# Small-parameter loads, bias-table expansion, low-part key operand and softmax-weight scratch layout in the hybrid attention and RWKV kernel

A Trainium2 kernel in Tile, reviewed for correctness before it was run.

## The reference

~~~python
import math
import jax, jax.numpy as jnp
from jax import lax
import numpy as np
D_MODEL = 1024
BATCH = 1
SEQ = 1024
DEPTH = 1
HEAD_DIM = 64
ATTN_HEADS_PER_GROUP = 8
DILATED_GROUPS = ((128, 1), (512, 4), (2048, 16))
N_GROUPS = 3
ATTN_WIDTH = ATTN_HEADS_PER_GROUP * HEAD_DIM
N_ATTN_HEADS = N_GROUPS * ATTN_HEADS_PER_GROUP
QBLOCK = 128
N_BUCKETS = 32
MAX_DISTANCE = 2048
RWKV_HEADS = 8
RWKV_HEAD_SIZE = 64
RWKV_WIDTH = RWKV_HEADS * RWKV_HEAD_SIZE
DECAY_LORA = 64
AAA_LORA = 64
GN_EPS = 64e-5
RMS_EPS = 1e-6
QKV_COLS = 3 * N_GROUPS * ATTN_WIDTH
OFF_ATTN_GATE = QKV_COLS
OFF_RWKV = OFF_ATTN_GATE + ATTN_WIDTH
RWKV_SHIFT_COLS = 3 * RWKV_WIDTH + DECAY_LORA + AAA_LORA
OFF_RWKV_GATE = OFF_RWKV + RWKV_SHIFT_COLS
OFF_MERGE = OFF_RWKV_GATE + RWKV_WIDTH
IN_COLS = OFF_MERGE + 2 * D_MODEL
kernel_name = "hybrid_dilated_attn_rwkv7_gated_merge"
def rms_norm(x, g):
    xf = x.astype(jnp.float32)
    y = xf * lax.rsqrt(jnp.mean(xf * xf, axis=-1, keepdims=True) + RMS_EPS) * g.astype(jnp.float32)
    return y.astype(x.dtype)
def t5_causal_bucket(dist):
    d = np.maximum(np.asarray(dist), 0)
    max_exact = N_BUCKETS // 2
    ratio = np.log(np.maximum(d, 1).astype(np.float32) / max_exact) / np.float32(math.log(MAX_DISTANCE / max_exact))
    large = max_exact + (ratio * (N_BUCKETS - max_exact)).astype(np.int32)
    large = np.minimum(large, N_BUCKETS - 1)
    return np.where(d < max_exact, d, large).astype(np.int32)
def dilated_group_attention(q, k, v, bias_table_g, window, dilation):
    B, S, H, Dh = q.shape
    L = S // dilation
    steps = window // dilation
    nb = -(-L // QBLOCK)
    Lp = nb * QBLOCK
    def to_blocks(t):
        t = t.reshape(B, L, dilation, H, Dh).transpose(0, 2, 3, 1, 4)
        t = jnp.pad(t, ((0, 0), (0, 0), (0, 0), (0, Lp - L), (0, 0)))
        return t.reshape(B, dilation, H, nb, QBLOCK, Dh)
    def with_prev(t):
        prev = jnp.pad(t, ((0, 0), (0, 0), (0, 0), (1, 0), (0, 0), (0, 0)))[:, :, :, :-1]
        return jnp.concatenate([prev, t], axis=4)
    qb = to_blocks(q)
    kb = with_prev(to_blocks(k))
    vb = with_prev(to_blocks(v))
    qi = np.arange(QBLOCK)[:, None] + QBLOCK
    ki = np.arange(2 * QBLOCK)[None, :]
    rel = qi - ki
    band = (rel >= 0) & (rel <= steps)
    has_prev = (np.arange(nb)[:, None, None] > 0) | (ki >= QBLOCK)[None]
    valid = band[None] & has_prev
    bucket = t5_causal_bucket(np.maximum(rel, 0) * dilation)
    bias = bias_table_g.astype(jnp.float32)[bucket].transpose(2, 0, 1)
    scale = 1.0 / math.sqrt(Dh)
    logits = jnp.einsum('bdhnqc,bdhnkc->bdhnqk', qb, kb) * scale + bias[None, None, :, None]
    logits = jnp.where(valid, logits, -jnp.inf)
    m = jnp.max(logits, axis=-1)
    p = jnp.exp(logits - m[..., None])
    s = jnp.sum(p, axis=-1)
    num = jnp.einsum('bdhnqk,bdhnkc->bdhnqc', p, vb)
    def unblock(t):
        C = t.shape[-1]
        t = t.reshape(B, dilation, H, Lp, C)[:, :, :, :L]
        return t.transpose(0, 3, 1, 2, 4).reshape(B, S, H, C)
    return unblock(num), unblock(s[..., None])[..., 0], unblock(m[..., None])[..., 0]
def rwkv7_scan(r, decay, k, v, a_in, b_in):
    B, S, H, N = r.shape
    xs = tuple(t.transpose(1, 0, 2, 3) for t in (r, decay, k, v, a_in, b_in))
    def step(state, inp):
        r_t, w_t, k_t, v_t, a_t, b_t = inp
        sa = jnp.einsum('bhvk,bhk->bhv', state, a_t)
        state = (state * w_t[:, :, None, :] + sa[..., None] * b_t[:, :, None, :]
                 + v_t[..., None] * k_t[:, :, None, :])
        y = jnp.einsum('bhvk,bhk->bhv', state, r_t)
        return state, y
    s0 = jnp.zeros((B, H, N, N), jnp.float32)
    _, ys = lax.scan(step, s0, xs)
    return ys.transpose(1, 0, 2, 3)
def setup_inputs(seed: int = 0) -> dict:
    key = jax.random.key(seed)
    ks = jax.random.split(key, 20)
    f32 = jnp.float32
    nrm = lambda k, shape: jax.random.normal(k, shape, f32)
    L = DEPTH
    return {
        "x": nrm(ks[0], (BATCH, SEQ, D_MODEL)),
        "pre_norm_gain": 1.0 + 0.05 * nrm(ks[1], (L, D_MODEL)),
        "w_in": nrm(ks[2], (L, D_MODEL, IN_COLS)) * D_MODEL ** -0.5,
        "rel_bias": 0.5 * nrm(ks[3], (N_BUCKETS, N_ATTN_HEADS)),
        "rwkv_shift_mix": jax.random.uniform(ks[4], (L, RWKV_SHIFT_COLS), f32),
        "rwkv_w0": jax.random.uniform(ks[5], (L, RWKV_WIDTH), f32, -6.0, 1.0),
        "rwkv_w_up": nrm(ks[6], (L, DECAY_LORA, RWKV_WIDTH)) * 0.5 * DECAY_LORA ** -0.5,
        "rwkv_a0": 0.5 * nrm(ks[7], (L, RWKV_WIDTH)),
        "rwkv_a_up": nrm(ks[8], (L, AAA_LORA, RWKV_WIDTH)) * 0.5 * AAA_LORA ** -0.5,
        "rwkv_k_k": 0.85 + 0.05 * nrm(ks[9], (L, RWKV_WIDTH)),
        "rwkv_k_a": 1.0 + 0.05 * nrm(ks[10], (L, RWKV_WIDTH)),
        "rwkv_r_k": 0.1 * nrm(ks[11], (L, RWKV_HEADS, RWKV_HEAD_SIZE)),
        "rwkv_ln_w": 1.0 + 0.05 * nrm(ks[12], (L, RWKV_WIDTH)),
        "rwkv_ln_b": 0.01 * nrm(ks[13], (L, RWKV_WIDTH)),
        "w_up_attn": nrm(ks[14], (L, ATTN_WIDTH, D_MODEL)) * ATTN_WIDTH ** -0.5,
        "w_up_rwkv": nrm(ks[15], (L, RWKV_WIDTH, D_MODEL)) * RWKV_WIDTH ** -0.5,
        "w_out": nrm(ks[16], (L, D_MODEL, D_MODEL)) * D_MODEL ** -0.5,
        "post_norm_gain": 1.0 + 0.05 * nrm(ks[17], (L, D_MODEL)),
    }
def reference(x, pre_norm_gain, w_in, rel_bias, rwkv_shift_mix, rwkv_w0, rwkv_w_up,
              rwkv_a0, rwkv_a_up, rwkv_k_k, rwkv_k_a, rwkv_r_k, rwkv_ln_w, rwkv_ln_b,
              w_up_attn, w_up_rwkv, w_out, post_norm_gain):
    B, S, D = x.shape
    f32 = jnp.float32
    for l in range(DEPTH):
        h = rms_norm(x, pre_norm_gain[l])
        proj = h @ w_in[l]
        qkv = proj[..., :QKV_COLS].astype(f32).reshape(
            B, S, 3, N_GROUPS, ATTN_HEADS_PER_GROUP, HEAD_DIM)
        nums, dens, maxes = [], [], []
        for g, (window, dilation) in enumerate(DILATED_GROUPS):
            table_g = rel_bias[:, g * ATTN_HEADS_PER_GROUP:(g + 1) * ATTN_HEADS_PER_GROUP]
            num, den, mx = dilated_group_attention(
                qkv[:, :, 0, g], qkv[:, :, 1, g], qkv[:, :, 2, g], table_g, window, dilation)
            nums.append(num); dens.append(den); maxes.append(mx)
        m_all = jnp.max(jnp.stack(maxes), axis=0)
        wts = [jnp.exp(mx - m_all) for mx in maxes]
        num_tot = sum(w[..., None] * n for w, n in zip(wts, nums))
        den_tot = sum(w * d for w, d in zip(wts, dens))
        o_attn = (num_tot / den_tot[..., None]).reshape(B, S, ATTN_WIDTH).astype(x.dtype)
        z_attn = proj[..., OFF_ATTN_GATE:OFF_RWKV]
        y_attn = (o_attn * jax.nn.silu(z_attn)) @ w_up_attn[l]
        pr = proj[..., OFF_RWKV:OFF_RWKV_GATE].astype(f32)
        pr_prev = jnp.pad(pr, ((0, 0), (1, 0), (0, 0)))[:, :-1]
        pr = pr + (pr_prev - pr) * rwkv_shift_mix[l].astype(f32)
        r = pr[..., :RWKV_WIDTH]
        k = pr[..., RWKV_WIDTH:2 * RWKV_WIDTH]
        v = pr[..., 2 * RWKV_WIDTH:3 * RWKV_WIDTH]
        w_low = pr[..., 3 * RWKV_WIDTH:3 * RWKV_WIDTH + DECAY_LORA]
        a_low = pr[..., 3 * RWKV_WIDTH + DECAY_LORA:]
        w_log = -jax.nn.softplus(-(rwkv_w0[l].astype(f32) + jnp.tanh(w_low) @ rwkv_w_up[l].astype(f32))) - 0.5
        decay = jnp.exp(-jnp.exp(w_log))
        a = jax.nn.sigmoid(rwkv_a0[l].astype(f32) + a_low @ rwkv_a_up[l].astype(f32))
        hs = (B, S, RWKV_HEADS, RWKV_HEAD_SIZE)
        kk = (k * rwkv_k_k[l].astype(f32)).reshape(hs)
        kk = kk / jnp.maximum(jnp.linalg.norm(kk, axis=-1, keepdims=True), 1e-12)
        k = k * (1.0 + (a - 1.0) * rwkv_k_a[l].astype(f32))
        r4, k4, v4 = r.reshape(hs), k.reshape(hs), v.reshape(hs)
        y = rwkv7_scan(r4, decay.reshape(hs), k4, v4, -kk, kk * a.reshape(hs))
        mu = jnp.mean(y, axis=-1, keepdims=True)
        var = jnp.mean(jnp.square(y - mu), axis=-1, keepdims=True)
        y = ((y - mu) * lax.rsqrt(var + GN_EPS)).reshape(B, S, RWKV_WIDTH)
        y = y * rwkv_ln_w[l].astype(f32) + rwkv_ln_b[l].astype(f32)
        bonus = jnp.sum(r4 * k4 * rwkv_r_k[l].astype(f32), axis=-1, keepdims=True) * v4
        o_rwkv = (y + bonus.reshape(B, S, RWKV_WIDTH)).astype(x.dtype)
        z_rwkv = proj[..., OFF_RWKV_GATE:OFF_MERGE]
        y_rwkv = (o_rwkv * jax.nn.silu(z_rwkv)) @ w_up_rwkv[l]
        g_attn = proj[..., OFF_MERGE:OFF_MERGE + D_MODEL]
        g_rwkv = proj[..., OFF_MERGE + D_MODEL:]
        merged = jax.nn.sigmoid(g_attn) * y_attn + jax.nn.sigmoid(g_rwkv) * y_rwkv
        out = merged @ w_out[l]
        x = x + rms_norm(out, post_norm_gain[l])
    return x
_drawn_inputs = setup_inputs
def setup_inputs(seed=0):
    import zlib
    import numpy as np
    out = dict(_drawn_inputs(seed))
    spreads = {}
    factors = {'rwkv_w_up': 3.391, 'rwkv_ln_b': 8.0}
    for name, (base, spread) in spreads.items():
        noise = np.random.default_rng([zlib.crc32(name.encode()), seed]).standard_normal(out[name].shape)
        drawn = base * np.exp(spread * noise) if base else spread * noise
        out[name] = __import__('jax').numpy.asarray(drawn.astype(out[name].dtype))
    for name, factor in factors.items():
        out[name] = (out[name] * factor).astype(out[name].dtype)
    return out
~~~

## The kernel before

This version passed the check below.

Parts that the change does not touch are left out, as marked.

~~~python
import itertools
import math
from contextlib import ExitStack, nullcontext
import concourse.bass as bass
import concourse.tile as tile
from concourse import mybir
from concourse.masks import make_identity
from concourse._compat import with_exitstack
F32 = mybir.dt.float32
F32R = mybir.dt.float32r
AF = mybir.ActivationFunctionType
ALU = mybir.AluOpType
PSUM = bass.MemoryType.PSUM
DRAM = bass.MemoryType.DRAM
P = 128
S = 1024
D = 1024
KT = 8
HD = 64
NH = 8
NPAIR = 4
AW = 512
RW = 512
OFF_Z = 4608
OFF_R = 5120
OFF_WA = OFF_R + 3 * RW
OFF_ZR = 6784
OFF_GA = 7296
OFF_GB = 8320
RMS_EPS = 1e-6
GN_EPS = 64e-5
C = 32
NC_ALL = S // C
SEG = 128
NSEG = S // SEG
HALF = 512
OFFS = 6000
ORDER = "prig"
YB = 2
BVB = 3
NFREE = 12
EARLY = 2
FILL = 48 * 13
CPS = SEG // C
KAPPA = math.exp(-0.5)
NEG = -1.0e30
GROUPS = ((128, 1), (512, 4), (2048, 16))
# ... lines 48 to 61 left out
UNITS, L_COLS = attention_units()
GROUP_COLS = [sum(u[3] for u in UNITS if u[0] == g) for g in range(3)]
GROUP_BASE = [0, GROUP_COLS[0], GROUP_COLS[0] + GROUP_COLS[1]]
# ... lines 65 to 86 left out
class Kernel:
# ... lines 88 to 91 left out
    def load_split(self, src, kt, col0):
        nc = self.nc
        out = []
        for k0 in range(0, kt, 4):
            st = self.wst.tile([P, 4, P], F32, name="wstage", tag="wstage")
            nc.sync.dma_start(st, src[k0 * P:(k0 + 4) * P, col0:col0 + P].rearrange("(k p) c -> p k c", p=P))
            hi = self.whl.tile([P, 4, P], F32R, name="whi", tag="whi")
            lo = self.whl.tile([P, 4, P], F32R, name="wlo", tag="wlo")
            self.split(st, hi, lo)
            out += [(hi[:, k], lo[:, k]) for k in range(4)]
        return out
    def split(self, x, hi, lo):
        if self.hi_on_dve:
            self.nc.vector.tensor_copy(hi, x)
# ... lines 106 to 108 left out
    def queued(self):
        return self.tc.issue_after(self.mark) if self.mark is not None else nullcontext()
    def proj(self, col0, evac, w=None):
        for _ in self.proj_steps(col0, evac, w):
            pass
    def proj_steps(self, col0, evac, w=None):
        nc = self.nc
        w = w or self.load_split(self.w_in, KT, col0)
        for half in range(2):
            ps = self.acc.tile([P, 512], F32, name="acc", tag="acc")
# ... lines 119 to 125 left out
    def span_steps(self, col0, span, evac):
        nc = self.nc
        w = self.load_split(self.w_in, KT, col0)
        ps = self.acc.tile([P, 512], F32, name="acc", tag="acc")
        part = lambda half, lo, k: self.hT[half][lo][:, k].rearrange("p (r i) -> p r i", i=64)[
            :, :, 32 * span:32 * span + 32]
        for k, (hi, lo) in enumerate(w):
            for j, (wt, x) in enumerate(((hi, 0), (hi, 1), (lo, 0))):
                yield
                with self.queued():
                    for half in range(2):
                        nc.tensor.matmul(ps[:, half * 256:half * 256 + 256], wt, part(half, x, k),
                                         start=k == 0 and j == 0 and half == 0, stop=k == KT - 1 and j == 2,
                                         skip_group_check=True)
        evac(ps)
    def nat(self, t, half):
        return t.rearrange("p (i r) -> p r i", r=16)[:, 8 * half:8 * half + 8]
    def gview(self, t, g, half):
        if g == 0:
            return self.nat(t, half)
        if g == 1:
            return t.rearrange("p (r i c) -> p c r i", r=4, c=4)[:, 2 * half:2 * half + 2]
        return t[:, 512 * half:512 * half + 512]
    def pview(self, ps, g):
        if g == 0:
            return ps.rearrange("p (r i) -> p r i", i=64)
        if g == 1:
            return ps.rearrange("p (c r i) -> p c r i", c=2, r=4)
        return ps
    def start(self):
        nc, tc, ctx, a = self.nc, self.tc, self.ctx, self.a
        pool = lambda **k: ctx.enter_context(tc.tile_pool(**k))
# ... lines 158 to 161 left out
        self.acc = pool(name="accp", bufs=3, space=PSUM)
        self.dram = pool(name="dram", bufs=1, space=DRAM)
        self.hstack = ExitStack()
        self.hpool = self.hstack.enter_context(tc.tile_pool(name="hT", bufs=1, side="right"))
        self.w_in = a["w_in"][0]
        self.ident = cst.tile([P, P], F32, name="ident")
        make_identity(nc, self.ident)
        self.eps = cst.tile([P, 3], F32, name="eps")
        nc.vector.memset(self.eps[:, 0:1], RMS_EPS)
        nc.vector.memset(self.eps[:, 1:2], GN_EPS)
        nc.vector.memset(self.eps[:, 2:3], 0.0)
        self.gain = cst.tile([P, KT], F32, name="gain")
        warm = cst.tile([P, 1], F32, name="warm")
# ... lines 175 to 177 left out
        with tc.tile_pool(name="xin", bufs=1) as xin, tc.tile_pool(name="xps", bufs=4, space=PSUM) as xps:
            tiles = []
            def load(t):
                x = xin.tile([P, D], F32, name="x", tag="x", bufs=5)
# ... lines 182 to 184 left out
            for t in range(4):
                load(t)
            nc.sync.dma_start(self.gain, a["pre_norm_gain"].rearrange("o (k p) -> p (o k)", p=P))
            for half in range(2):
                hh = self.hpool.tile([P, KT, 512], F32R, name=f"hh{half}")
                hl = self.hpool.tile([P, KT, 512], F32R, name=f"hl{half}")
                self.hT.append((hh, hl))
# ... lines 192 to 194 left out
                for j in range(4):
# ... lines 196 to 198 left out
                    sq = xin.tile([P, D], F32, name="sq", tag="sq", bufs=2)
                    st = xin.tile([P, 2], F32, name="st", tag="st", bufs=4)
                    if half:
                        nc.vector.tensor_tensor_reduce(sq, x, x, 1.0, 0.0, ALU.mult, ALU.add, st[:, 0:1])
                    else:
                        nc.scalar.activation(sq, x, AF.Square, accum_out=st[:, 0:1])
                    nc.scalar.activation(st[:, 1:2], st[:, 0:1], AF.Sqrt, bias=self.eps[:, 0:1], scale=1.0 / D)
                    nc.vector.reciprocal(st[:, 0:1], st[:, 1:2])
                    xn = xin.tile([P, D], F32, name="xn", tag="xn", bufs=5)
                    nc.vector.tensor_scalar(xn, x, st[:, 0:1], None, ALU.mult)
                    xs.append(xn)
                for k in range(KT):
                    ps = xps.tile([P, 512], F32, name="xT", tag="xT")
                    for j in range(4):
                        nc.tensor.transpose(ps[:, j * P:(j + 1) * P], xs[j][:, k * P:(k + 1) * P], self.ident)
                    nc.scalar.activation(hh[:, k], ps, AF.Copy, scale=self.gain[:, k:k + 1])
                    nc.vector.scalar_tensor_tensor(hl[:, k], ps, self.gain[:, k:k + 1], hh[:, k].bitcast(F32),
                                                   ALU.mult, ALU.subtract)
    def bias_table(self):
        nc, tc, a = self.nc, self.tc, self.a
        self.bias_d = self.dram.tile([24, P, 384], F32, name="bias_d")
        with tc.tile_pool(name="bs", bufs=1) as bs, tc.tile_pool(name="bps", bufs=2, space=PSUM) as bps:
            oh = bs.tile([32, 1152], F32, name="oh")
            nc.sync.dma_start(oh, a["onehot"])
            rb = bs.tile([32, 24], F32, name="rb")
            nc.sync.dma_start(rb, a["rel_bias"])
            fl = bs.tile([24, 1152], F32, name="fl")
            nc.sync.dma_start(fl, bass.AP(tensor=a["fill"].tensor, offset=a["fill"].offset, ap=[[0, 24], [1, 1152]]))
            bsb = bs.tile([24, 1152], F32, name="bsb")
            for g in range(3):
                ps = bps.tile([P, 512], F32, name="pb", tag="pb")
                c = slice(g * 384, g * 384 + 384)
                nc.tensor.matmul(ps[0:24, 0:384], rb, oh[:, c], start=True, stop=True)
                nc.vector.tensor_tensor(bsb[:, c], ps[0:24, 0:384], fl[:, c], ALU.add)
            for g in range(3):
                row = bsb[g * 8:g * 8 + 8, None, g * 384:(g + 1) * 384]
                nc.sync.dma_start(self.bias_d[g * 8:g * 8 + 8], row.to_broadcast([8, P, 384]))
    def rwkv(self):
        nc, tc, a, cst = self.nc, self.tc, self.a, self.cst
        self.orw_d = self.dram.tile([NPAIR, P, S], F32, name="orw_d")
        self.szr_d = self.dram.tile([NPAIR, P, S], F32, name="szr_d")
        self.ga_d = self.dram.tile([KT, P, S], F32, name="ga_d")
        self.tb_d = self.dram.tile([KT, P, S], F32, name="tb_d")
        with ExitStack() as ctx:
            pool = lambda **k: ctx.enter_context(tc.tile_pool(**k))
            self.rc = rc = pool(name="rc", bufs=1)
            self.rw = pool(name="rw", bufs=1)
            self.ps_ch = pool(name="ps_ch", bufs=1, space=PSUM)
            self.ps_y = pool(name="ps_y", bufs=1, space=PSUM)
            self.ps_g = pool(name="ps_g", bufs=3, space=PSUM)
            vecs = rc.tile([P, 45], F32, name="vecs")
            used = [0]
            def cols(name, n):
                t = vecs[:, used[0]:used[0] + n]
                used[0] += n
                if name is None:
                    return t
                src = a[name]
                if len(src.shape) == 3:
                    src = src.rearrange("o h n -> o (h n)")
                nc.sync.dma_start(t, src.rearrange("o (k p) -> p (o k)", p=P))
                return t
            self.mix = cols("rwkv_shift_mix", 13)
            self.w0 = cols("rwkv_w0", 4)
            self.a0 = cols("rwkv_a0", 4)
            self.k_k = cols("rwkv_k_k", 4)
            self.k_a = cols("rwkv_k_a", 4)
            self.r_k = cols("rwkv_r_k", 4)
            self.ln_w = cols("rwkv_ln_w", 4)
            self.ln_b = cols("rwkv_ln_b", 4)
            self.sgn = rc.tile([P, 1], F32, name="sgn")
            nc.vector.memset(self.sgn, 1.0)
            nc.vector.memset(self.sgn[0:32], -1.0)
            nc.vector.memset(self.sgn[64:96], -1.0)
            self.k_a1 = cols(None, 4)
            for t in (self.w0, self.a0, self.k_a):
                nc.vector.tensor_scalar(t, t, 0.5, None, ALU.mult)
            nc.vector.tensor_scalar(self.k_a1, self.k_a, -1.0, 1.0, ALU.mult, ALU.add)
            self.waup = rc.tile([P, RW], F32, name="waup")
            nc.sync.dma_start(self.waup[0:64], a["rwkv_w_up"][0])
            nc.sync.dma_start(self.waup[64:128], a["rwkv_a_up"][0])
            self.gmask = rc.tile([P, 64], F32, name="gmask")
            nc.sync.dma_start(self.gmask, a["gmask"])
            self.blk = rc.tile([P, P], F32, name="blk")
            nc.vector.memset(self.blk, 0.0)
            nc.vector.memset(self.blk[0:64, 0:64], 1.0)
            nc.vector.memset(self.blk[64:128, 64:128], 1.0)
            self.hs = rc.tile([P, NPAIR, 2 * NPAIR], F32, name="hs")
# ... lines 287 to 290 left out
            self.selp = rc.tile([2 * NPAIR, NPAIR, P], F32, name="selp")
            ps = self.ps_g.tile([P, NPAIR, SEG], F32, name="pg", tag="pg")
# ... lines 293 to 295 left out
            self.mhalf = rc.tile([P, 1], F32, name="mhalf")
            nc.vector.memset(self.mhalf, -0.5)
            self.smask = rc.tile([P, NPAIR * SEG], F32, name="smask")
# ... lines 299 to 301 left out
            for i in range(3):
                self.gt.append(rc.tile([P, NPAIR, CPS, 2, C], F32, name=f"gt{i}"))
            for i in range(2):
                self.tt.append(rc.tile([P, NPAIR, CPS, C], F32, name=f"tt{i}"))
            self.st = self.rw.tile([P, NPAIR, HD], F32, name="state", tag="state", bufs=2)
            nc.vector.memset(self.st, 0.0)
            self.wa = rc.tile([P, S], F32, name="wa")
            raw = self.rw.tile([P, 1 + S], F32, name="waraw", tag="xinv")
            nc.vector.memset(raw[:, 0:1], 0.0)
            self.proj(OFF_WA, lambda half, ps: nc.scalar.copy(self.nat(raw[:, 1:], half), self.pview(ps, 0)), self.w_wa)
            for t0 in range(0, S, 512):
                d = self.t_("q").rearrange("p a t -> p (a t)")
                nc.gpsimd.tensor_tensor(d, raw[:, t0:t0 + 512], raw[:, t0 + 1:t0 + 513], ALU.subtract)
                nc.vector.scalar_tensor_tensor(self.wa[:, t0:t0 + 512], d, self.mix[:, 12:13],
                                               raw[:, t0 + 1:t0 + 513], ALU.mult, ALU.add)
            nc.scalar.activation(self.wa[0:64], self.wa[0:64], AF.Tanh)
            self.raw_d = self.dram.tile([3, NPAIR, P, 1 + S], F32, name="raw_d")
            zero = rc.tile([P, 3 * NPAIR], F32, name="zero")
            nc.vector.memset(zero, 0.0)
            nc.sync.dma_start(self.raw_d.rearrange("i p q t -> q (i p) t")[:, :, 0:1], zero[:, :, None])
            for f in self.span_chunks(0):
                for _ in f:
# ... lines 324 to 332 left out
            for i in range(NSEG):
# ... lines 334 to 342 left out
                            segs.append(self.rwkv_inputs(i + 2))
                        if what == "g" and i + 2 < NSEG:
                            self.rwkv_gram(segs[i + 2])
                if i == 0:
                    for _ in free:
                        pass
                for u in range(n := FILL * (i + 1) // NSEG - FILL * i // NSEG):
                    self.mark = steps[u * len(steps) // n]
                    next(fill)
            for _ in fill:
                pass
            self.mark = None
            self.rwkv_post(segs[NSEG - 1])
    def gate(self, d, g):
        nc = self.nc
        def evac(half, ps):
            t = self.ev.tile([P, 512], F32, name="tb", tag="zt")
            if g:
                nc.scalar.activation(t, ps, AF.Tanh, scale=0.5)
            else:
                nc.vector.tensor_copy(t, ps)
            nc.sync.dma_start((self.ga_d, self.tb_d)[g][d, :, half * 512:half * 512 + 512], t)
        return self.proj_steps((OFF_GA, OFF_GB)[g] + d * P, evac)
    def span_chunks(self, span):
        nc = self.nc
        def chunk(p, i):
            def evac(ps):
                t = self.ev.tile([P, HALF], F32, name="rv", tag="zt")
                nc.scalar.copy(t.rearrange("p (i r) -> p r i", r=16), ps.rearrange("p (r i) -> p r i", i=32))
                nc.sync.dma_start(self.raw_d[i, p, :, 1 + span * HALF:1 + (span + 1) * HALF], t)
            return self.span_steps(OFF_R + i * RW + p * P, span, evac)
        return [chunk(p, i) for i in range(3) for p in range(NPAIR)]
    def by_head(self, q, floor):
        nc = self.nc
        n = 2 * NPAIR
        ps = self.ps_g.tile([P, NPAIR, SEG], F32, name="pg", tag="pg")
        for p in range(NPAIR):
            nc.tensor.matmul(ps[:, 0, 2 * p:2 * p + 2], q[:, p], self.hs[:, p, 2 * p:2 * p + 2], start=True, stop=True)
        rn = self.rw.tile([P, n], F32, name="rn", tag="rn", bufs=2)
        nc.vector.tensor_scalar(rn, ps[:, 0, 0:n], floor, None, ALU.max)
        nc.gpsimd.tensor_tensor(rn, rn, self.mhalf.to_broadcast([P, n]), ALU.pow)
        nc.tensor.transpose(ps[0:n, 1], rn, self.ident)
        rt = self.rw.tile([n, SEG], F32, name="rt", tag="rt")
        nc.vector.tensor_copy(rt, ps[0:n, 1])
        out = self.ps_g.tile([P, NPAIR, SEG], F32, name="pg", tag="pg")
        for p in range(NPAIR):
            nc.tensor.matmul(out[:, p], self.selp[:, p], rt, start=True, stop=True)
        return out
    def z_chunks(self):
        nc = self.nc
        def chunk(hp):
            def evac(half, ps):
                t = self.ev.tile([P, 512], F32, name="zt", tag="zt")
# ... lines 396 to 400 left out
    def t_(self, tag, bufs=1):
        return self.rw.tile([P, NPAIR, SEG], F32, name=tag, tag=tag, bufs=bufs)
    def rwkv_inputs(self, s):
# ... lines 404 to 407 left out
        for i, (dst, m0) in enumerate(((r, 0), (k, 4), (v, 8))):
            raw = self.rw.tile([P, NPAIR, 1 + SEG], F32, name="raw", tag="raw", bufs=2)
# ... lines 410 to 416 left out
        for lo, dst, b0 in ((0, sig, self.w0), (64, aa, self.a0)):
            ps = self.ps_g.tile([P, NPAIR, SEG], F32, name="pg", tag="pg")
# ... lines 419 to 436 left out
        wc = self.rw.tile([P, NPAIR, CPS, 1], F32, name="wc", tag="wc", bufs=2)
# ... lines 438 to 442 left out
    def rwkv_gram(self, sg):
# ... lines 444 to 448 left out
        ar = self.rw.tile([P, NPAIR, CPS, 2 * C], F32, name="ar", tag="ar", bufs=3)
        bk = self.rw.tile([P, NPAIR, CPS, 2 * C], F32, name="bk", tag="bk")
# ... lines 451 to 459 left out
        for p0 in (0, 2):
            t = self.rw.tile([P, 2, CPS, 2 * C], F32, name="bw", tag=f"bw{p0}")
# ... lines 462 to 469 left out
        tin_d = self.dram.tile([nh, C, C], F32, name=f"tin_d{s}")
        gm = self.gmask.rearrange("p (b t) -> p b t", t=C)[:, None].to_broadcast([P, 2 * CPS, 2, C])
        for p0 in (0, 2):
            ps = self.ps_g.tile([P, 2, CPS, 2 * C], F32, name="pg", tag="pg")
# ... lines 474 to 483 left out
        x = self.rw.tile([nh, C, C], F32, name="xinv", tag="xinv", bufs=1)
        nc.sync.dma_start(x, tin_d)
        tm = self.rw.tile([nh, 240], F32, name="xtmp", tag="xtmp", bufs=1)
# ... lines 487 to 493 left out
        x_d = self.dram.tile([nh, C, C], F32, name=f"x_d{s}")
# ... lines 495 to 500 left out
    def rwkv_rows(self, sg):
# ... lines 502 to 505 left out
        bkt = self.rw.tile([P, NPAIR, CPS, HD], F32, name="bkt", tag="bkt", bufs=2)
        uv = self.rw.tile([P, NPAIR, CPS, HD], F32, name="uv", tag="uv", bufs=2)
        for p0 in (0, 2):
            ps = self.ps_g.tile([P, 2, CPS // 2, 2, HD], F32, name="pg", tag="pg")
# ... lines 510 to 516 left out
        ps = self.ps_g.tile([P, NPAIR, SEG], F32, name="pg", tag="pg")
# ... lines 518 to 522 left out
        ps = self.ps_g.tile([P, NPAIR, SEG], F32, name="pg", tag="pg")
# ... lines 524 to 527 left out
    def rwkv_chain(self, sg):
        nc = self.nc
        ar, gt, bkt, uv, tt, wc = (sg[n] for n in ("ar", "gt", "bkt", "uv", "tt", "wc"))
        yt = self.rw.tile([P, NPAIR, 2, HD], F32, name="yt", tag="yt", bufs=YB)
# ... lines 532 to 535 left out
        for ch in range(CPS):
            st = self.st
            sw = self.rw.tile([P, NPAIR, HD], F32, name="sw", tag="sw", bufs=1)
            nc.gpsimd.tensor_tensor(sw, st, wc[:, :, ch].to_broadcast([P, NPAIR, HD]), ALU.mult)
            py = self.ps_y.tile([P, NPAIR, HD], F32, name="rhs", tag="rhs")
            rs = self.rw.tile([P, NPAIR, HD], F32, name="rhs_s", tag="rhs_s", bufs=1)
# ... lines 542 to 550 left out
            ps = self.ps_ch.tile([P, NPAIR, HD], F32, name="upd", tag="ch")
# ... lines 552 to 556 left out
            ps = self.ps_ch.tile([P, NPAIR, HD], F32, name="snew", tag="ch")
# ... lines 558 to 560 left out
            sn = self.rw.tile([P, NPAIR, HD], F32, name="state", tag="state", bufs=2)
# ... lines 562 to 570 left out
    def rwkv_post(self, sg):
# ... lines 572 to 576 left out
        sm = self.rw.tile([P, n], F32, name="sm", tag="sm", bufs=2)
# ... lines 578 to 585 left out
        ps = self.ps_g.tile([P, NPAIR, SEG], F32, name="pg", tag="pg")
# ... lines 587 to 594 left out
    def up_split(self, pool, k, src, name):
        hi = pool.tile([P, S], F32R, name=f"{name}h{k}", tag=f"{name}h{k}", bufs=1)
        lo = pool.tile([P, S], F32R, name=f"{name}l{k}", tag=f"{name}l{k}", bufs=1)
        self.split(src, hi, lo)
        return hi, lo
    def up(self, w, parts, d, evac):
        nc = self.nc
        w = self.load_split(w, NPAIR, d * P)
        for half in range(2):
            ps = self.acc.tile([P, 512], F32, name="acc", tag="acc")
            c = slice(half * 512, half * 512 + 512)
            for k, ((oh, ol), (hi, lo)) in enumerate(zip(parts, w)):
                nc.tensor.matmul(ps, hi, oh[:, c], start=k == 0, stop=False)
                nc.tensor.matmul(ps, hi, ol[:, c], start=False, stop=False)
                nc.tensor.matmul(ps, lo, oh[:, c], start=False, stop=k == NPAIR - 1)
            evac(half, ps)
    def attention(self):
        nc, tc, a, cst = self.nc, self.tc, self.a, self.cst
        self.oat_d = self.dram.tile([NPAIR, P, S], F32, name="oat_d")
        self.n_md = 0
        self.hi_on_dve = True
        with ExitStack() as ctx:
            pool = lambda **k: ctx.enter_context(tc.tile_pool(**k))
            self.at = at = pool(name="at", bufs=1, side="right")
            early = ExitStack()
            self.ae = ae = early.enter_context(tc.tile_pool(name="ae", bufs=1))
            self.ps_w = pool(name="ps_w", bufs=3, space=PSUM)
            self.ps_pv = pool(name="ps_pv", bufs=2, space=PSUM)
            self.bias = []
            for i in range(2):
                b = ae.tile([P, 640], F32, name=f"bias{i}")
                nc.vector.memset(b[:, 512:], NEG)
                self.bias.append(b)
            for hp in range(NPAIR):
                self.attn_pair(hp)
            early.close()
            self.rwkv_parts()
    def t4(self):
        return self.at.tile([P, S], F32, name="t4", tag="t4", bufs=3)
    def attn_pair(self, hp):
        nc = self.nc
        at = self.at
        for i in range(2):
            b = self.bias[i]
            for g in range(3):
                src = self.bias_d[g * 8 + 2 * hp + i]
                band = lambda off, rows, n: bass.AP(tensor=src.tensor, offset=src.offset + off, ap=[[383, rows], [1, n]])
                if g < 2:
                    nc.sync.dma_start(b[:, g * 256:g * 256 + 256], band(127, P, 256))
                else:
                    nc.sync.dma_start(b[0:64, 512:576], band(255, 64, 64))
                    nc.sync.dma_start(b[64:128, 576:640], band(255, 64, 64))
        st = self.ae.tile([P, 3, 2, 2, 8], F32, name="st", tag="st", bufs=2)
        nums = []
        for g in range(3):
            gi = (g + 2) % 3
            units = [u for u in UNITS if u[0] == g]
            tile = lambda name: self.ae.tile([P, S], F32R, name=name, tag=name)
            qs2, ks2, kl = [tile("q0"), tile("q1")], [tile("k0"), tile("k1")], tile("kl")
            own = (slice(0, 64), slice(64, 128))
            def queries(half, ps):
                for h in range(2):
                    a, b = own[h], own[1 - h]
                    hi, pv = self.gview(qs2[h][a], g, half), self.pview(ps[a], g)
                    nc.scalar.activation(hi, pv, AF.Copy, scale=0.125)
                    nc.vector.scalar_tensor_tensor(self.gview(qs2[h][b], g, half), pv, 0.125, hi.bitcast(F32),
                                                   ALU.mult, ALU.subtract)
            def keys(half, ps):
                for h in range(2):
                    a, b = own[h], own[1 - h]
                    hi, pv = self.gview(ks2[h][a], g, half), self.pview(ps[a], g)
                    nc.scalar.copy(hi, pv)
                    nc.gpsimd.tensor_copy(self.gview(ks2[h][b], g, half), hi.bitcast(F32))
                    nc.vector.tensor_tensor(self.gview(kl[a], g, half), pv, hi.bitcast(F32), ALU.subtract)
            self.proj(g * AW + hp * P, queries)
            self.proj(3 * AW + g * AW + hp * P, keys)
            L = []
            for h in range(2):
                l = self.ae.tile([P, max(GROUP_COLS)], F32, name=f"L{h}", tag=f"L{h}", bufs=2)
                L.append(l)
                for _, n, k0, w, l0, bo in units:
                    l0 -= GROUP_BASE[g]
                    ps = self.ps_w.tile([P, 512], F32, name="pw", tag="pw")
                    qc, kc = slice(128 * n, 128 * n + 128), slice(k0, k0 + w)
                    nc.tensor.matmul(ps[:, :w], qs2[h][:, qc], ks2[h][:, kc], start=True, stop=False)
                    nc.tensor.matmul(ps[:, :w], qs2[h][own[h], qc], kl[own[h], kc], start=False, stop=True)
                    nc.vector.tensor_tensor_reduce(l[:, l0:l0 + w], ps[:, :w], self.bias[h][:, bo:bo + w],
                                                   1.0, -3.0e38, ALU.add, ALU.max, st[:, gi, 0, h, n:n + 1])
                nm = self.ae.tile([P, 8], F32, name="nm", tag="nm", bufs=2)
                nc.vector.tensor_scalar(nm, st[:, gi, 0, h], -1.0, None, ALU.mult)
                for _, n, k0, w, l0, bo in units:
                    ls = l[:, l0 - GROUP_BASE[g]:l0 - GROUP_BASE[g] + w]
                    nc.scalar.activation(ls, ls, AF.Exp, bias=nm[:, n:n + 1], scale=1.0,
                                         accum_out=st[:, gi, 1, h, n:n + 1])
            if g == 2:
                wd = self.group_weights(st)
            vt = self.t4()
            self.proj(6 * AW + g * AW + hp * P,
                      lambda half, ps: nc.vector.tensor_copy(self.gview(vt, g, half), self.pview(ps, g)))
            v = at.tile([P, 8, 2, P], F32R, name="v", tag="v", bufs=2)
            for b in range(2):
                ps = self.ps_w.tile([P, 512], F32, name="pw", tag="pw")
# ... lines 697 to 700 left out
                nc.scalar.copy(dh, p4)
                nc.vector.tensor_tensor(v[:, 4 * b:4 * b + 4, :, HD:], p4, dh.bitcast(F32), ALU.subtract)
            num = at.tile([P, S], F32, name="num", tag=f"num{g}")
            nums.append(num)
            for h in range(2):
                self.weighted_values(g, h, L[h], v, num)
        sz = self.t4()
        self.proj(OFF_Z + hp * P, lambda half, ps: nc.vector.tensor_copy(sz[:, half * 512:half * 512 + 512], ps))
        o = self.t4()
        for g in range(3):
            w = at.tile([P, S], F32, name="wb", tag="wb")
            for h in range(2):
                nc.sync.dma_start(w[h * 64:h * 64 + 64], wd[h, g:g + 1].to_broadcast([64, S]))
            if g == 0:
                r3 = lambda t: t.rearrange("p (r i) -> p r i", r=16)
                nc.vector.tensor_tensor(r3(o), nums[g].rearrange("p (i r) -> p r i", r=16), r3(w), ALU.mult)
                continue
# ... lines 718 to 721 left out
            nc.vector.tensor_tensor(o, o, w, ALU.add)
        for half in range(2):
            c = slice(half * 512, half * 512 + 512)
            t = at.tile([P, 512], F32, name="tz", tag="tz")
            nc.scalar.activation(t, sz[:, c], AF.Tanh, scale=0.5)
            nc.vector.scalar_tensor_tensor(sz[:, c], t, 1.0, sz[:, c], ALU.add, ALU.mult)
            nc.vector.scalar_tensor_tensor(o[:, c], o[:, c], 0.5, sz[:, c], ALU.mult, ALU.mult)
        nc.sync.dma_start(self.oat_d[hp], o)
    def weighted_values(self, g, h, L, v, num):
        nc, at = self.nc, self.at
        keys = {}
        for _, n, k0, w, l0, bo in (u for u in UNITS if u[0] == g):
            for b in range(w // P):
                keys.setdefault(k0 // P + b, []).append((n, l0 - GROUP_BASE[g] + b * P))
        batches, room = [], 0
        for kb, qs in sorted(keys.items(), key=lambda e: (len(e[1]) < 2, e[0])):
            if room < len(qs):
                batches.append([])
                room = 4
            batches[-1].append((kb, qs))
            room -= len(qs)
        pv = [self.ps_pv.tile([P, 512], F32, name="pv", tag="pv") for _ in range(2)]
        left = [sum(n // 4 == half for qs in keys.values() for n, _ in qs) for half in range(2)]
        fresh = [True, True]
        for batch in batches:
            ps = self.ps_w.tile([P, 512], F32, name="pw", tag="pw")
            blocks = [q for _, qs in batch for q in qs]
            cw = len(blocks) * P
            for j, (n, l0) in enumerate(blocks):
                nc.tensor.transpose(ps[:, j * P:(j + 1) * P], L[:, l0:l0 + P], self.ident)
            ph = at.tile([P, 512], F32R, name="ph", tag="ph", bufs=2)
            pl = at.tile([P, 512], F32R, name="pl", tag="pl", bufs=2)
            nc.scalar.copy(ph[:, :cw], ps[:, :cw])
            nc.vector.tensor_tensor(pl[:, :cw], ps[:, :cw], ph[:, :cw].bitcast(F32), ALU.subtract)
            j = 0
            for kb, qs in batch:
                runs = [qs] if len({n // 4 for n, _ in qs}) == 1 else [[q] for q in qs]
                for run in runs:
                    half, c0, w = run[0][0] // 4, run[0][0] % 4 * P, len(run) * P
                    left[half] -= len(run)
                    cols = slice(j * P, j * P + w)
                    nc.tensor.matmul(pv[half][:, c0:c0 + w], v[:, kb, h], ph[:, cols], start=fresh[half], stop=False,
                                     skip_group_check=True)
                    nc.tensor.matmul(pv[half][0:64, c0:c0 + w], v[:, kb, h, 0:HD], pl[:, cols], start=False,
                                     stop=left[half] == 0, skip_group_check=True)
                    fresh[half] = False
                    j += len(run)
        rows = slice(h * 64, h * 64 + 64)
        for half in range(2):
            c = slice(half * 512, half * 512 + 512)
            nc.scalar.copy(num[rows, c], pv[half][64:128])
            nc.vector.tensor_tensor(num[rows, c], num[rows, c], pv[half][0:64], ALU.add)
    def group_weights(self, st):
        nc, at = self.nc, self.at
        ps = self.ps_w.tile([P, 512], F32, name="pw", tag="pw")
        nc.tensor.transpose(ps[0:96, 0:P], st.rearrange("p g s h n -> p (g s h n)"), self.ident)
        mt = at.tile([96, P], F32, name="mt", tag="mt")
# ... lines 779 to 781 left out
        md = self.dram.tile([96, P], F32, name=f"md{self.n_md}")
        self.n_md += 1
        nc.sync.dma_start(md, mt)
        t = at.tile([8, 3, 2, 256], F32, name="gs", tag="gs")
        nc.sync.dma_start(t[:, 1], md[0:32].rearrange("(s q b) u -> q s (b u)", s=2, b=2))
        for s in range(2):
            for h in range(2):
                r0 = 16 * s + 8 * h
                nc.sync.dma_start(t[4 * h:4 * h + 4, 0, s].rearrange("r (n u) -> r n u", n=8),
                                  md[64 + r0:72 + r0].rearrange("n (r u) -> r n u", r=4))
                nc.sync.dma_start(t[4 * h:4 * h + 4, 2, s].rearrange("r (c i) -> r c i", c=4),
                                  md[32 + r0:40 + r0].rearrange("j u -> (j u)").rearrange("(c r i) -> r c i", c=4, r=4))
        ci = lambda g, s: t[:, g, s].rearrange("q (c i) -> q c i", c=4) if g == 2 else \
            t[:, g, s].rearrange("q (i c) -> q c i", c=4)
        m = at.tile([8, 4, 64], F32, name="gm", tag="gm")
        nc.vector.tensor_tensor(m, ci(0, 0), ci(1, 0), ALU.max)
        nc.vector.tensor_tensor(m, m, ci(2, 0), ALU.max)
        for g in range(3):
            nc.vector.tensor_tensor(ci(g, 0), ci(g, 0), m, ALU.subtract)
        nc.scalar.activation(t[:, :, 0], t[:, :, 0], AF.Exp)
        nc.vector.tensor_tensor(t[:, :, 1], t[:, :, 0], t[:, :, 1], ALU.mult)
        nc.vector.tensor_tensor(m, ci(0, 1), ci(1, 1), ALU.add)
        nc.vector.tensor_tensor(m, m, ci(2, 1), ALU.add)
        nc.vector.reciprocal(m, m)
        wt = at.tile([8, 3, 4, 64], F32, name="wt", tag="wt")
        for g in range(3):
            nc.vector.tensor_tensor(wt[:, g], ci(g, 0), m, ALU.mult)
        wd = self.dram.tile([2, 3, S], F32, name=f"wd{self.n_md}")
        for h in range(2):
            nc.sync.dma_start(wd[h].rearrange("g s -> (g s)").rearrange("(u r i) -> r u i", r=4, i=64),
                              wt[4 * h:4 * h + 4].rearrange("q g c i -> q (g c) i"))
        return wd
    def rwkv_parts(self):
        nc = self.nc
        self.fu = fu = self.ctx.enter_context(self.tc.tile_pool(name="fu", bufs=1))
        self.whole = whole = lambda name, tag: fu.tile([P, S], F32, name=name, tag=tag, bufs=2)
# ... lines 818 to 825 left out
    def finish(self):
        nc, tc, a = self.nc, self.tc, self.a
        with ExitStack() as ctx:
            pool = lambda **k: ctx.enter_context(tc.tile_pool(**k))
            fin = pool(name="fin", bufs=1)
            quarter = lambda name: fin.tile([P, 512], F32, name=name, tag="gl", bufs=4)
            whole, orw = self.whole, self.orw
            for d in range(EARLY, KT):
                for _ in self.gate(d, 0):
                    pass
            self.hstack.close()
            wo = pool(name="wo", bufs=1, side="right")
            w0 = [wo.tile([P, KT, 512], F32R, name=f"wo0{i}") for i in range(2)]
            def gated(gate, half, d):
                t = quarter("gl")
                nc.sync.dma_start(t, gate[d, :, half * 512:half * 512 + 512])
                return t
            part = lambda d, half, dt: fin.tile([P, 512], dt, name="ml", tag=f"ml{d}{half}")
            m = [[part(d, half, F32) for half in range(2)] for d in range(KT)]
            pg = fin.tile([P, D], F32, name="pgain")
# ... lines 846 to 852 left out
            mh = [self.fu.tile([P, S], F32R, name="mh", tag=f"orw{'hl'[d % 2]}{d // 2}") for d in range(KT)]
            ml = [[None, None] for d in range(KT)]
            with tc.tile_pool(name="oatp", bufs=1, side="right") as op:
# ... lines 856 to 874 left out
            w1 = [w1p.tile([P, KT, 512], F32R, name=f"wo1{i}") for i in range(2)]
# ... lines 876 to 879 left out
            sums = fin.tile([P, 8, 4], F32, name="sums")
            first = fin.tile([P, 8, 512], F32, name="first")
            for half in range(2):
                wh, wl = (w0, w1)[half]
                for t in range(8):
                    st = sums[:, t]
                    ps = self.acc.tile([P, 512], F32, name="acc", tag="acc")
# ... lines 887 to 908 left out
    def wout_part(self, w, cb, k0):
        hi, lo = w
        st = self.wst.tile([P, 4, P], F32, name="wstage", tag="wstage")
# ... lines 912 to 923 left out
_INS = ["x", "pre_norm_gain", "w_in", "rel_bias", "rwkv_shift_mix", "rwkv_w0", "rwkv_w_up", "rwkv_a0", "rwkv_a_up",
        "rwkv_k_k", "rwkv_k_a", "rwkv_r_k", "rwkv_ln_w", "rwkv_ln_b", "w_up_attn", "w_up_rwkv", "w_out",
        "post_norm_gain"]
def kernel(**inputs):
# ... lines 928 to 936 left out
    for name, a in given.items():
        arrays[f"in_{name}_dram"] = a
        args[name] = nc.dram_tensor(f"in_{name}_dram", a.shape, _mybir.dt.from_np(a.dtype), kind="ExternalInput").ap()
    args["out"] = nc.dram_tensor("out_0_dram", (1, S, D), _mybir.dt.float32, kind="ExternalOutput").ap()
# ... lines 941 to 945 left out
~~~

## The change

The change moves the small RWKV parameter loads to the start of the kernel, into a pool of their own, so they arrive while the input is being normalised. It stores the relative-bias table as 24 compact rows and spreads the 128-fold expansion into per-head DRAM tiles over the RWKV segments. It gives each head a full-height low-part key operand whose other half is zero, so both logit matmuls use all 128 contraction rows. It pays for that space by sharing the gate scratch with the weight tile and by writing the group weights over the softmax-sum half of `gs`, whose axes are reordered.

~~~diff
--- before.py
+++ after.py
@@ -163,8 +163,10 @@
         self.dram = pool(name="dram", bufs=1, space=DRAM)
         self.hstack = ExitStack()
         self.hpool = self.hstack.enter_context(tc.tile_pool(name="hT", bufs=1, side="right"))
         self.w_in = a["w_in"][0]
+        self.sstack = ExitStack()
+        self.small = self.sstack.enter_context(tc.tile_pool(name="small", bufs=1))
         self.ident = cst.tile([P, P], F32, name="ident")
         make_identity(nc, self.ident)
         self.eps = cst.tile([P, 3], F32, name="eps")
         nc.vector.memset(self.eps[:, 0:1], RMS_EPS)
@@ -184,8 +186,9 @@
                 tiles.append(x)
             for t in range(4):
                 load(t)
             nc.sync.dma_start(self.gain, a["pre_norm_gain"].rearrange("o (k p) -> p (o k)", p=P))
+            self.small_loads()
             for half in range(2):
                 hh = self.hpool.tile([P, KT, 512], F32R, name=f"hh{half}")
                 hl = self.hpool.tile([P, KT, 512], F32R, name=f"hl{half}")
                 self.hT.append((hh, hl))
@@ -213,27 +216,56 @@
                         nc.tensor.transpose(ps[:, j * P:(j + 1) * P], xs[j][:, k * P:(k + 1) * P], self.ident)
                     nc.scalar.activation(hh[:, k], ps, AF.Copy, scale=self.gain[:, k:k + 1])
                     nc.vector.scalar_tensor_tensor(hl[:, k], ps, self.gain[:, k:k + 1], hh[:, k].bitcast(F32),
                                                    ALU.mult, ALU.subtract)
+    def small_loads(self):
+        nc, a = self.nc, self.a
+        vecs = self.small.tile([P, 45], F32, name="vecs")
+        used = [0]
+        def cols(name, n):
+            t = vecs[:, used[0]:used[0] + n]
+            used[0] += n
+            if name is None:
+                return t
+            src = a[name]
+            if len(src.shape) == 3:
+                src = src.rearrange("o h n -> o (h n)")
+            nc.sync.dma_start(t, src.rearrange("o (k p) -> p (o k)", p=P))
+            return t
+        self.mix = cols("rwkv_shift_mix", 13)
+        self.w0 = cols("rwkv_w0", 4)
+        self.a0 = cols("rwkv_a0", 4)
+        self.k_k = cols("rwkv_k_k", 4)
+        self.k_a = cols("rwkv_k_a", 4)
+        self.r_k = cols("rwkv_r_k", 4)
+        self.ln_w = cols("rwkv_ln_w", 4)
+        self.ln_b = cols("rwkv_ln_b", 4)
+        self.k_a1 = cols(None, 4)
+        self.waup = self.small.tile([P, RW], F32, name="waup")
+        nc.sync.dma_start(self.waup[0:64], a["rwkv_w_up"][0])
+        nc.sync.dma_start(self.waup[64:128], a["rwkv_a_up"][0])
+        self.gmask = self.small.tile([P, 64], F32, name="gmask")
+        nc.sync.dma_start(self.gmask, a["gmask"])
     def bias_table(self):
         nc, tc, a = self.nc, self.tc, self.a
-        self.bias_d = self.dram.tile([24, P, 384], F32, name="bias_d")
+        self.bias_d = [self.dram.tile([P, 384], F32, name=f"bias_d{n}") for n in range(24)]
         with tc.tile_pool(name="bs", bufs=1) as bs, tc.tile_pool(name="bps", bufs=2, space=PSUM) as bps:
             oh = bs.tile([32, 1152], F32, name="oh")
             nc.sync.dma_start(oh, a["onehot"])
             rb = bs.tile([32, 24], F32, name="rb")
             nc.sync.dma_start(rb, a["rel_bias"])
             fl = bs.tile([24, 1152], F32, name="fl")
             nc.sync.dma_start(fl, bass.AP(tensor=a["fill"].tensor, offset=a["fill"].offset, ap=[[0, 24], [1, 1152]]))
             bsb = bs.tile([24, 1152], F32, name="bsb")
+            self.bias_r = self.dram.tile([24, 384], F32, name="bias_r")
             for g in range(3):
                 ps = bps.tile([P, 512], F32, name="pb", tag="pb")
                 c = slice(g * 384, g * 384 + 384)
                 nc.tensor.matmul(ps[0:24, 0:384], rb, oh[:, c], start=True, stop=True)
                 nc.vector.tensor_tensor(bsb[:, c], ps[0:24, 0:384], fl[:, c], ALU.add)
-            for g in range(3):
-                row = bsb[g * 8:g * 8 + 8, None, g * 384:(g + 1) * 384]
-                nc.sync.dma_start(self.bias_d[g * 8:g * 8 + 8], row.to_broadcast([8, P, 384]))
+                nc.sync.dma_start(self.bias_r[g * 8:g * 8 + 8], bsb[g * 8:g * 8 + 8, c])
+    def bias_rows(self, n):
+        self.nc.sync.dma_start(self.bias_d[n], self.bias_r[n:n + 1].to_broadcast([P, 384]))
     def rwkv(self):
         nc, tc, a, cst = self.nc, self.tc, self.a, self.cst
         self.orw_d = self.dram.tile([NPAIR, P, S], F32, name="orw_d")
         self.szr_d = self.dram.tile([NPAIR, P, S], F32, name="szr_d")
@@ -245,41 +277,15 @@
             self.rw = pool(name="rw", bufs=1)
             self.ps_ch = pool(name="ps_ch", bufs=1, space=PSUM)
             self.ps_y = pool(name="ps_y", bufs=1, space=PSUM)
             self.ps_g = pool(name="ps_g", bufs=3, space=PSUM)
-            vecs = rc.tile([P, 45], F32, name="vecs")
-            used = [0]
-            def cols(name, n):
-                t = vecs[:, used[0]:used[0] + n]
-                used[0] += n
-                if name is None:
-                    return t
-                src = a[name]
-                if len(src.shape) == 3:
-                    src = src.rearrange("o h n -> o (h n)")
-                nc.sync.dma_start(t, src.rearrange("o (k p) -> p (o k)", p=P))
-                return t
-            self.mix = cols("rwkv_shift_mix", 13)
-            self.w0 = cols("rwkv_w0", 4)
-            self.a0 = cols("rwkv_a0", 4)
-            self.k_k = cols("rwkv_k_k", 4)
-            self.k_a = cols("rwkv_k_a", 4)
-            self.r_k = cols("rwkv_r_k", 4)
-            self.ln_w = cols("rwkv_ln_w", 4)
-            self.ln_b = cols("rwkv_ln_b", 4)
             self.sgn = rc.tile([P, 1], F32, name="sgn")
             nc.vector.memset(self.sgn, 1.0)
             nc.vector.memset(self.sgn[0:32], -1.0)
             nc.vector.memset(self.sgn[64:96], -1.0)
-            self.k_a1 = cols(None, 4)
             for t in (self.w0, self.a0, self.k_a):
                 nc.vector.tensor_scalar(t, t, 0.5, None, ALU.mult)
             nc.vector.tensor_scalar(self.k_a1, self.k_a, -1.0, 1.0, ALU.mult, ALU.add)
-            self.waup = rc.tile([P, RW], F32, name="waup")
-            nc.sync.dma_start(self.waup[0:64], a["rwkv_w_up"][0])
-            nc.sync.dma_start(self.waup[64:128], a["rwkv_a_up"][0])
-            self.gmask = rc.tile([P, 64], F32, name="gmask")
-            nc.sync.dma_start(self.gmask, a["gmask"])
             self.blk = rc.tile([P, P], F32, name="blk")
             nc.vector.memset(self.blk, 0.0)
             nc.vector.memset(self.blk[0:64, 0:64], 1.0)
             nc.vector.memset(self.blk[64:128, 64:128], 1.0)
@@ -342,8 +348,10 @@
                         if what == "i" and i + 2 < NSEG:
                             segs.append(self.rwkv_inputs(i + 2))
                         if what == "g" and i + 2 < NSEG:
                             self.rwkv_gram(segs[i + 2])
+                for n in range(3 * i, 3 * i + 3):
+                    self.bias_rows(n)
                 if i == 0:
                     for _ in free:
                         pass
                 for u in range(n := FILL * (i + 1) // NSEG - FILL * i // NSEG):
@@ -352,8 +360,9 @@
             for _ in fill:
                 pass
             self.mark = None
             self.rwkv_post(segs[NSEG - 1])
+        self.sstack.close()
     def gate(self, d, g):
         nc = self.nc
         def evac(half, ps):
             t = self.ev.tile([P, 512], F32, name="tb", tag="zt")
@@ -624,8 +633,11 @@
             for i in range(2):
                 b = ae.tile([P, 640], F32, name=f"bias{i}")
                 nc.vector.memset(b[:, 512:], NEG)
                 self.bias.append(b)
+            self.kl = [ae.tile([P, S], F32R, name=f"kl{h}") for h in range(2)]
+            for h in range(2):
+                nc.vector.memset(self.kl[h][64 - 64 * h:128 - 64 * h].bitcast(F32), 0.0)
             for hp in range(NPAIR):
                 self.attn_pair(hp)
             early.close()
             self.rwkv_parts()
@@ -649,9 +661,9 @@
         for g in range(3):
             gi = (g + 2) % 3
             units = [u for u in UNITS if u[0] == g]
             tile = lambda name: self.ae.tile([P, S], F32R, name=name, tag=name)
-            qs2, ks2, kl = [tile("q0"), tile("q1")], [tile("k0"), tile("k1")], tile("kl")
+            qs2, ks2, kl = [tile("q0"), tile("q1")], [tile("k0"), tile("k1")], self.kl
             own = (slice(0, 64), slice(64, 128))
             def queries(half, ps):
                 for h in range(2):
                     a, b = own[h], own[1 - h]
@@ -664,9 +676,9 @@
                     a, b = own[h], own[1 - h]
                     hi, pv = self.gview(ks2[h][a], g, half), self.pview(ps[a], g)
                     nc.scalar.copy(hi, pv)
                     nc.gpsimd.tensor_copy(self.gview(ks2[h][b], g, half), hi.bitcast(F32))
-                    nc.vector.tensor_tensor(self.gview(kl[a], g, half), pv, hi.bitcast(F32), ALU.subtract)
+                    nc.vector.tensor_tensor(self.gview(kl[h][a], g, half), pv, hi.bitcast(F32), ALU.subtract)
             self.proj(g * AW + hp * P, queries)
             self.proj(3 * AW + g * AW + hp * P, keys)
             L = []
             for h in range(2):
@@ -676,9 +688,9 @@
                     l0 -= GROUP_BASE[g]
                     ps = self.ps_w.tile([P, 512], F32, name="pw", tag="pw")
                     qc, kc = slice(128 * n, 128 * n + 128), slice(k0, k0 + w)
                     nc.tensor.matmul(ps[:, :w], qs2[h][:, qc], ks2[h][:, kc], start=True, stop=False)
-                    nc.tensor.matmul(ps[:, :w], qs2[h][own[h], qc], kl[own[h], kc], start=False, stop=True)
+                    nc.tensor.matmul(ps[:, :w], qs2[h][:, qc], kl[h][:, kc], start=False, stop=True)
                     nc.vector.tensor_tensor_reduce(l[:, l0:l0 + w], ps[:, :w], self.bias[h][:, bo:bo + w],
                                                    1.0, -3.0e38, ALU.add, ALU.max, st[:, gi, 0, h, n:n + 1])
                 nm = self.ae.tile([P, 8], F32, name="nm", tag="nm", bufs=2)
                 nc.vector.tensor_scalar(nm, st[:, gi, 0, h], -1.0, None, ALU.mult)
@@ -721,9 +733,9 @@
             nc.vector.tensor_tensor(w4, n, w4, ALU.mult)
             nc.vector.tensor_tensor(o, o, w, ALU.add)
         for half in range(2):
             c = slice(half * 512, half * 512 + 512)
-            t = at.tile([P, 512], F32, name="tz", tag="tz")
+            t = at.tile([P, 512], F32, name="tz", tag="wb")
             nc.scalar.activation(t, sz[:, c], AF.Tanh, scale=0.5)
             nc.vector.scalar_tensor_tensor(sz[:, c], t, 1.0, sz[:, c], ALU.add, ALU.mult)
             nc.vector.scalar_tensor_tensor(o[:, c], o[:, c], 0.5, sz[:, c], ALU.mult, ALU.mult)
         nc.sync.dma_start(self.oat_d[hp], o)
@@ -781,30 +793,30 @@
                               ps[64:96, 0:P].rearrange("p (u r) -> p r u", r=4))
         md = self.dram.tile([96, P], F32, name=f"md{self.n_md}")
         self.n_md += 1
         nc.sync.dma_start(md, mt)
-        t = at.tile([8, 3, 2, 256], F32, name="gs", tag="gs")
-        nc.sync.dma_start(t[:, 1], md[0:32].rearrange("(s q b) u -> q s (b u)", s=2, b=2))
+        t = at.tile([8, 2, 3, 256], F32, name="gs", tag="gs")
+        nc.sync.dma_start(t[:, :, 1], md[0:32].rearrange("(s q b) u -> q s (b u)", s=2, b=2))
         for s in range(2):
             for h in range(2):
                 r0 = 16 * s + 8 * h
-                nc.sync.dma_start(t[4 * h:4 * h + 4, 0, s].rearrange("r (n u) -> r n u", n=8),
+                nc.sync.dma_start(t[4 * h:4 * h + 4, s, 0].rearrange("r (n u) -> r n u", n=8),
                                   md[64 + r0:72 + r0].rearrange("n (r u) -> r n u", r=4))
-                nc.sync.dma_start(t[4 * h:4 * h + 4, 2, s].rearrange("r (c i) -> r c i", c=4),
+                nc.sync.dma_start(t[4 * h:4 * h + 4, s, 2].rearrange("r (c i) -> r c i", c=4),
                                   md[32 + r0:40 + r0].rearrange("j u -> (j u)").rearrange("(c r i) -> r c i", c=4, r=4))
-        ci = lambda g, s: t[:, g, s].rearrange("q (c i) -> q c i", c=4) if g == 2 else \
-            t[:, g, s].rearrange("q (i c) -> q c i", c=4)
+        ci = lambda g, s: t[:, s, g].rearrange("q (c i) -> q c i", c=4) if g == 2 else \
+            t[:, s, g].rearrange("q (i c) -> q c i", c=4)
         m = at.tile([8, 4, 64], F32, name="gm", tag="gm")
         nc.vector.tensor_tensor(m, ci(0, 0), ci(1, 0), ALU.max)
         nc.vector.tensor_tensor(m, m, ci(2, 0), ALU.max)
         for g in range(3):
             nc.vector.tensor_tensor(ci(g, 0), ci(g, 0), m, ALU.subtract)
-        nc.scalar.activation(t[:, :, 0], t[:, :, 0], AF.Exp)
-        nc.vector.tensor_tensor(t[:, :, 1], t[:, :, 0], t[:, :, 1], ALU.mult)
+        nc.scalar.activation(t[:, 0], t[:, 0], AF.Exp)
+        nc.vector.tensor_tensor(t[:, 1], t[:, 0], t[:, 1], ALU.mult)
         nc.vector.tensor_tensor(m, ci(0, 1), ci(1, 1), ALU.add)
         nc.vector.tensor_tensor(m, m, ci(2, 1), ALU.add)
         nc.vector.reciprocal(m, m)
-        wt = at.tile([8, 3, 4, 64], F32, name="wt", tag="wt")
+        wt = t[:, 1].rearrange("q g (c i) -> q g c i", c=4)
         for g in range(3):
             nc.vector.tensor_tensor(wt[:, g], ci(g, 0), m, ALU.mult)
         wd = self.dram.tile([2, 3, S], F32, name=f"wd{self.n_md}")
         for h in range(2):
~~~

## The check

The check is the build for the chip, then a run in the instruction-level simulator with its race detector on. The run must end, and the outputs must be finite and agree with the reference within bounds. The ways it can end:

A. it passes
B. a data race: two accesses to the same memory (SBUF, PSUM or DRAM) that nothing orders, a PSUM bank conflict among them
C. a semaphore race: a wait that different increments can meet, or an increment or clear that is not ordered with a wait and can change what the wait sees
D. deadlock or hang: instructions wait on each other for ever, whether the build finds the cycle, the simulator stops, or the run times out
E. NaN or inf turns up in an output or on the way
F. wrong values: finite, but they differ from the reference by more than the check allows
G. a read of memory that was never written or still holds another tile's data, or an access out of bounds
H. the build refuses the kernel: no space, an operand or instruction that the hardware rules do not allow, or a check of the builder such as low-precision accumulation
I. the chip stops the program with an error

## The review, before the run

**Low-part keys (highest risk).** `kl` was one tile per group and is now two persistent tiles.
- The memset covers `self.kl[h][64 - 64 * h:128 - 64 * h]`. That is rows 64–127 for h=0 and rows 0–63 for h=1, exactly the complement of `own[h]`.
- `keys` fills `kl[h][a]` for both halves through `gview`, so all 1024 columns are written before use. No row read by `kl[h][:, kc]` is unwritten.
- `qs2[h]` holds the high part of q in `own[h]` and the residual in the other rows. The second matmul therefore gives q_hi·k_lo + q_lo·0, the old value. Both matmuls of the group now have the same 128-row shape.
- Rewrites across g and hp are ordinary WAR dependences inside one tile, which Tile tracks.
- The doubtful point is `.bitcast(F32)` on the memset. Every other visible write into a float32r tile goes through a float32r view. A builder rule that float32r matmul inputs need a float32r producer would refuse this. No supplied page states such a rule, and zero is exact in either format.

**Space.** In the attention phase `ae` gains one 4 KiB tile. `at` loses `tz` (2 KiB) and `wt` (3·4·64·4 = 3 KiB), so the net is 1 KiB less per partition. `small` holds about 2.5 KiB. In `rwkv` it replaces the same bytes taken out of `rc`. In `start` it sits beside about 48 KiB of `xin`, well short of the crowded phases.

**Pool order.** `small` opens on the left, and the visible left pools opened after it (`xin`, `bs`, `rc`, `rw`) close before `self.sstack.close()`. `hT` is on the right side. The visible users of `mix`, `w0`, `waup`, `gmask` and `k_a1` run inside `rwkv`. The column count is 13 + 7·4 + 4 = 45, matching `vecs`.

**Bias table.**
- `bias_r[g*8:g*8+8]` takes rows g·8 to g·8+7 at columns `c`, after the add for that g.
- `range(3 * i, 3 * i + 3)` over eight segments covers n = 0..23 once each, before attention reads.
- Each `bias_d{n}` has its own name, as the `gt{i}` tiles already do.
- The DRAM-to-DRAM broadcast uses the same `to_broadcast` form as the `wd` loads, and only the source repeats.
- `src` is now a whole tile rather than a slice, and the code needs `src.tensor` and `src.offset`. Tiles already act as access patterns (`rearrange`, `to_broadcast`), so this should hold.
- The largest skewed index is 127 + 127·383 + 255 = 49023, below 128·384 = 49152.
- Tile orders the write in `bias_rows` before the band read through the DRAM tile.

**`gs` reorder.**
- `t` is now [q, s, g, 256]. All three load forms, `ci`, the exp on `t[:, 0]` and the product into `t[:, 1]` use the new axis order consistently.
- `t[:, :, 1]` is [8, 2, 256], matching the source `q s (b u)`.
- `wt` aliases `t[:, 1]`. Its writes follow both adds that read `ci(*, 1)`, and they read only `ci(g, 0)` and `m`, so no live input is overwritten.
- `(g c)` merges because 256 = 4·64. The slot is held until the `wd` DMAs finish, and Tile tracks that read.

**`tz` on tag `wb`.** There is one slot, sized to the 4 KiB tile. The g=2 `w` is released after `o += w`, which needs nothing from `tz`. Each `tz` half is released after its use, before the next pair's `w`. There is no slot cycle.

**PSUM and semaphores.** Bank counts are unchanged and no manual semaphore is added.

**Numerics.** Only exact zero terms are added and storage is moved.

The place that deserves least trust is the memset of float32r tiles through a float32 view.

Chances: A 78%, B 3%, C 1%, D 3%, E 1%, F 3%, G 2%, H 8%, I 1%.

Forecast: A

## The result

The version passed the check. It also gave the right result on a Trainium2 chip.

## Which parts matter

Each of these was run through the same check:

- the change without its part at lines 785 to 806 (from `t = at.tile([8, 3, 2, 256], F32, name="gs", tag="gs")`) of the kernel before: was refused by the build ("ValueError: Not enough space for pool "ae" with 59.8125 kb per partition, max_allocated=0 in MemoryType.SB. There was 58.75 kb per partition left /   Pool allocated at kernel.py:629 /   line 954, in kernel: hybrid_layer(tc, args)")

## Why

**Space in the attention phase.** This is the place the runs decide. With the part at lines 785 to 806 left out, the build refused pool `ae`: it needed 59.8125 kb per partition and 58.75 kb was left, a shortfall of 1.0625 kb.

That part removes the separate `wt` tile. `wt` is 3·4·64 fp32 values, or 3 KiB in pool `at`. Giving it back leaves 61.75 kb, so the full change fits with 1.9375 kb to spare.

The 59.8125 kb agrees with the code. `bias0` and `bias1` take 5, the two `kl` tiles 8, the four q and k tiles 16, `st` 0.75 and `nm` 0.0625. The remaining 30 kb goes to the four `L` buffers.

The same arithmetic makes two other lines necessary; neither was run on its own.
- `tag="wb"` for `tz` saves 2 KiB. Without it the pool would be 0.0625 kb short.
- `self.sstack.close()` returns `vecs`, `waup` and `gmask`, which are 180 + 2048 + 256 = 2484 bytes. The margin is 1984 bytes, so an open `small` pool should also have been refused.

**Aliased weights.** `wt = t[:, 1].rearrange("q g (c i) -> q g c i", c=4)` overwrites the weighted sums. Both adds that read `ci(0, 1)`, `ci(1, 1)` and `ci(2, 1)` come earlier. The writes read only `ci(g, 0)` and `m`, so nothing still needed is lost. Writing weights before the second add would give finite wrong values.

The axis swap is what makes the alias usable. The output DMA merges `(g c)`, which needs the g step to equal 4·64 = 256. In the old order [q, g, s, 256] the g step was 512, and the merge would have no single step. The three load forms, `ci`, the exp and the product all moved to the new order together. One left behind would have indexed the wrong axis: a shape or range error in some of these places, mixed groups or mixed maxima and sums in others.

**Full-height low parts.** `kl[h][:, kc]` reads all 128 rows. The memset covers `64 - 64 * h:128 - 64 * h`, and `keys` writes `kl[h][a]` with `a = own[h]`. The two ranges are complementary for both heads, and both halves of the columns are written. The zero rows cancel the q residual in the other half of `qs2[h]`, which leaves the old product.

A memset on `own[h]` instead would leave the complement unwritten, and the matmul would read it: a refused read, whether that memory was never written or still belongs to an earlier tile. `keys` never touches the zero rows, so one memset serves all pairs and groups. The build accepted the memset through `.bitcast(F32)`.

**Bias table.** `bias_r` gets its eight rows per g after that g's add. `range(3 * i, 3 * i + 3)` over eight segments names 0 to 23 once each. All expansions are issued in `rwkv`, before `attn_pair` reads `bias_d`, and Tile orders each write and read through the DRAM tiles. Stopping one segment short would leave three tables unwritten.

**Early parameters.** `small_loads` loads `waup` and the first 41 columns of `vecs` before the in-place scaling in `rwkv`, which also writes the last four (`k_a1`), and the tiles carry that order. The column count is still 45.

**Not settled.** Only the scratch part was tried by omission. The bias split, the early loads and the zeroed `kl` have no run of their own. What the change gains in time is not shown.

## On a chip

A simulator pass covers one modelled run; on a chip a shared queue does not ensure that a DMA sees what an earlier DMA wrote, and the second has to wait on the first's completion semaphore, as the Trainium skill's page "DMA: Bandwidth & Descriptors" states, and the `bias_r` to `bias_d` to `bias` chain relies on Tile placing those waits. Here the chip run is reported as giving the right result, which supports the code but does not prove every timing.

## The review in hindsight

The forecast was right. The step that decided it was the walk over every changed place, including the space count: "the net is 1 KiB less per partition". The build's figures bear this out. Taking back the 2 KiB and 3 KiB savings and the extra 4 KiB tile puts the margin before the change at 0.9375 kb and after it at 1.9375 kb. Comparison with a version that already fitted was a sound way to close the question for the attention phase.

What the review left out concerns space. It put least trust in the float32r memset, which built without complaint; one pass does not show that doubt to have been unreasonable. The tight place was the budget of pool `ae`, where dropping the scratch part alone was refused. The review gave the net but did not say that the fit depends on each saving. It also checked the closing of `small` only as pool order, although its 2484 bytes exceed the final margin.

The case for `kl` named the complementary rows and the zero product exactly, and the `wt` case named the two adds that must come first. Both arguments hold as written.

## What to carry to other kernels

When a change adds a persistent tile to a full pool, count the bytes of every saving that pays for it, and check that pools meant to be short-lived are closed before the crowded phase. When a result is written over a scratch region, list the last read of that region and check that merged axes still have one step. When an operand is widened to full height, check that the added rows are written with a value that adds nothing to the product, such as zero against finite values, and that the written ranges are exact complements.
